# A change to a kernel

A Trainium2 kernel in raw Bass for eight cores. Each change is traced through the code before it is run; then its result is given, and at the end why.

## The inputs

From the reference program:

~~~python
D_MODEL = 4096
BATCH = 4
SEQ = 2048
DEPTH = 1
DEC_BATCH = 128
DEC_SEQ = 4
PAST_LEN = 16384
PAGE_SIZE = 128
N_MEM = 256
D_POOL = 3 * D_MODEL // 8
D_CONV = 3 * D_MODEL // 8
D_XATTN = D_MODEL - D_POOL - D_CONV
N_XHEADS = 4
XHEAD_DIM = D_XATTN // N_XHEADS
POOL_WINDOWS = (2, 4, 8, 16)
N_POOL_GROUPS = len(POOL_WINDOWS)
POOL_GROUP = D_POOL // N_POOL_GROUPS
POOL_STATE = max(POOL_WINDOWS) - 1
CONV_WIDTH = 31
CONV_STATE = CONV_WIDTH - 1
D_IN = 2 * D_POOL + 3 * D_CONV + 2 * D_XATTN
EPS = 1e-6
kernel_name = "pool_conv_memory_hybrid_step"
def setup_inputs(seed: int = 0) -> dict:
    key = jax.random.key(seed)
    ks = jax.random.split(key, 24)
    f32 = jnp.float32
    nrm = lambda k, shape, scale: jax.random.normal(k, shape, f32) * scale
    return {
        "x_prompt": nrm(ks[0], (BATCH, SEQ, D_MODEL), 1.0),
        "mem_prompt": nrm(ks[1], (BATCH, N_MEM, D_MODEL), 1.0),
        "x_sample": nrm(ks[2], (DEC_BATCH, DEC_SEQ, D_MODEL), 1.0),
        "cache_mem_k": nrm(ks[3], (DEPTH, DEC_BATCH, N_MEM, N_XHEADS, XHEAD_DIM), 1.0),
        "cache_mem_v": nrm(ks[4], (DEPTH, DEC_BATCH, N_MEM, N_XHEADS, XHEAD_DIM), 1.0),
        "state_pool": nrm(ks[5], (DEPTH, DEC_BATCH, POOL_STATE, D_POOL), 1.0),
        "state_conv": nrm(ks[6], (DEPTH, DEC_BATCH, CONV_STATE, D_CONV), 0.5),
        "norm_g": 1.0 + nrm(ks[7], (DEPTH, D_MODEL), 0.02),
        "mem_norm_g": 1.0 + nrm(ks[8], (DEPTH, D_MODEL), 0.02),
        "w_in": nrm(ks[9], (DEPTH, D_MODEL, D_IN), D_MODEL ** -0.5),
        "w_mem_k": nrm(ks[10], (DEPTH, D_MODEL, D_XATTN), D_MODEL ** -0.5),
        "w_mem_v": nrm(ks[11], (DEPTH, D_MODEL, D_XATTN), D_MODEL ** -0.5),
        "w_pool": nrm(ks[12], (DEPTH, N_POOL_GROUPS, POOL_GROUP, POOL_GROUP), POOL_GROUP ** -0.5),
        "pool_scale": 1.0 + nrm(ks[13], (DEPTH, D_POOL), 0.02),
        "w_dw": nrm(ks[14], (DEPTH, CONV_WIDTH, D_CONV), CONV_WIDTH ** -0.5),
        "b_dw": nrm(ks[15], (DEPTH, D_CONV), 0.01),
        "conv_ln_g": 1.0 + nrm(ks[16], (DEPTH, D_CONV), 0.02),
        "conv_ln_b": nrm(ks[17], (DEPTH, D_CONV), 0.01),
        "w_pw": nrm(ks[18], (DEPTH, D_CONV, D_CONV), D_CONV ** -0.5),
        "w_out": nrm(ks[19], (DEPTH, D_MODEL, D_MODEL), D_MODEL ** -0.5),
        "final_norm_g": 1.0 + nrm(ks[20], (D_MODEL,), 0.02),
    }
~~~

## The kernel

This version passes the check below. Parts that the changes do not touch are left out, as marked.

~~~python
import contextlib
import collections
import numpy as np
import concourse.bass as bass
import concourse.mybir as mybir
from concourse.bass_utils import run_bass_kernel_spmd
F32 = mybir.dt.float32
BF16 = mybir.dt.bfloat16
AF = mybir.ActivationFunctionType
ALU = mybir.AluOpType
AX = mybir.AxisListType
NCORES = 8
D = 4096
NPR = 1024
NH = 32
NS = 64
NT = NPR + NH + NS
W = NPR + NS
EPS = 1e-6
POOLW = (2, 4, 8, 16)
C_G, C_MG, C_PSC, C_BDW, C_LNG, C_LNB, C_WDW, C_INV, C_END = 0, 32, 64, 76, 88, 100, 112, 484, 548
# ... lines 22 to 38 left out
    ("u", 9, (8,), 291), ("gg", 10, (), 294), ("vv", 10, (), 304), ("u", 10, (), 309), ("u", 11, (), 313), ("ga", 9, (), 316),
    ("ga", 10, (9,), 325), ("gg", 11, (10,), 334), ("vv", 11, (), 343), ("ga", 11, (), 348), ("mix", 11, (), 348),
    ("q", 0, (), 356), ("q", 1, (), 366), ("q", 2, (), 376), ("q", 3, (), 384), ("q", 4, (), 384), ("st", 0, (), 384),
    ("q", 5, (), 384), ("q", 6, (), 384), ("q", 7, (), 384),
)
SCORES = [("s", j // 3) if j % 3 == 1 else ("p", j - (j + 1) // 3) for j in range(12)]
# ... lines 45 to 51 stand in the diff
FINISH = {PLACE[7, t] + (1 if t < 7 else 0): t for t in range(8)}
FINISH[PLACE[7, 9]] = 8
FT = (0, 1, 2, 3, 4, 5, 6)
WO_AT = (10, 11, 12, 0, 1, 2, 3, 4, 5, 6, 7, 8, 9, 10, 0, 1, 2, 3, 4, 5, 6, 8, 9, 10, 7, 0, 1, 2, 3, 4, 5, 6)
WO_ORDER = tuple(range(20)) + (20, 21, 24, 22, 23, 25, 26, 27, 28, 29, 30, 31)
# ... lines 57 to 60 left out
        self.sem, self.known, self.by = sem, known, by
        self.n, self.found = 0, {}
    def up(self, *name):
        assert not name or name not in self.found or self.by > 1, name
        self.n += self.by
        self.found[name] = self.n
        return self.by
    def at(self, *name):
        return self.by if self.known is None else self.known[name]
def build_program(known=None):
    nc = bass.Bass("TRN2", target_bir_lowering=False)
    def din(name, shape):
        return nc.dram_tensor(name, list(shape), F32, kind="ExternalInput").ap()
    def dout(name, shape):
        return nc.dram_tensor(name, list(shape), F32, kind="ExternalOutput").ap()
# ... lines 76 to 91 left out
    y_d = dout("y", [W, D])
# ... lines 93 to 98 left out
    with contextlib.ExitStack() as st:
        ntile = [0]
        def at(name, off, shape, dt):
            ntile[0] += 1
            size = int(np.prod(shape)) * (4 if dt is F32 else 2)
            assert off % 32 == 0 and BASE + off + size <= TOP, (name, off, size, TOP - BASE)
            return nc.alloc_sbuf_tensor_at("%s_%d" % (name, ntile[0]), [128] + list(shape), dt, offset=BASE + off)
        HT = at("HT", 0, [32, NT], BF16)
        HTS = 32 * NT * 2
# ... lines 108 to 110 left out
        IDB = at("IDB", o + 2208, [128], BF16)
        NST = at("NST", o + 2720, [36], F32)
        R = o + 2880
        R_SS = R + 26112
# ... lines 115 to 117 left out
        R_EA = R + 99200
# ... lines 119 to 126 left out
        EU = at("EU", R_AT, [EUW], F32)
        TW = [at("TW", R_AT + 5440 * (1 + i), [EUW], F32) for i in range(2)]
        SGt = at("SGt", R_AT + 10880, [W], F32)
        PL = [at("PL", R_AT + 16320 + 2176 * i, [W], BF16) for i in range(3)]
        WP = at("WP", R_AT + 22848, [3, 384], BF16)
# ... lines 132 to 136 left out
        HM = at("HM", R_YB + 21760, [32, 256], BF16)
        KST = [at("KST", R_END, [256], F32), at("KST", R_YB + 38144, [256], F32)]
        XT = [at("XT", R, [D], F32), at("XT", R + 16384, [D], F32), at("XT", R_AT + 512, [D], F32)]
        XN = [at("XN", R_YB + 4352, [D], BF16), at("XN", R_YB + 13056, [D], BF16)]
# ... lines 141 to 143 left out
        QC = at("QC", R + 78336, [1, W], BF16)
        Q = [QA[:, c, :] for c in range(5)] + [QB[:, 0, :], QB[:, 1, :], QC[:, 0, :]]
        MU = at("MU", R_EA, [W], F32)
        RS = at("RS", R_EA + 4352, [W], F32)
        ONF = at("ONF", R_END, [128], F32)
        LNX = [at("LNX", R_SS + 2176 * LN_ORDER.index(j), [W], BF16) for j in range(12)]
        CCB = [at("CCB", R + 52224 + 2176 * j, [W], BF16) for j in range(12)]
        c_off = [R + 80512] + [R_Q + 2176 * c for c in range(5)] + [R_HI, R_LO]
        CCC = [at("CCC", c_off[c], [W], BF16) for c in range(8)]
        SGB = at("SGB", R + 82688, [W], F32)
        KT = at("KT", R_EA, [8, 256], BF16)
        PB = at("PB", R_EA + 4096, [4, 256], BF16)
# ... lines 156 to 158 left out
        VB = at("VB", R_SS, [2, 1024], BF16)
        SGC = [at("SGC", R_SS + 4096 + 4352 * i, [W], F32) for i in range(2)]
        w_off = [8192 * i for i in range(8)] + [R_SS + 8192 * i for i in range(3)] + [HTS, HTS + 8192]
        WO = [at("wo", off, [8, 512], BF16) for off in w_off]
        XY = [at("XY", off, [512], F32) for off in [R_EA + 2048 * i for i in range(4)] + [R + 82688, R + 84736, 65536, 67584]]
        JK = at("JK", 65536 + 4096, [512], BF16)
        SSQ = at("SSQ", 65536 + 5120, [9, 8], F32)
        SP2 = at("SP2", 65536 + 5568, [8], F32)
        R2 = at("R2", 65536 + 5440, [32], F32)
        MH = at("MH", R + 112256, [128], F32)
        YF = [at("YF", R_SS + 4096 * i, [1024], F32) for i in range(6)]
        FG = at("FG", HTS, [D], F32)
        YC = [at("YC", HTS + 16384 + 4096 * i, [1024], F32) for i in range(2)]
        YQ = [at("YQ", off, [512], F32) for off in (R + 78336, R - 2880)]
        CC = CCA + CCB + CCC
        PZ = [st.enter_context(nc.psum_tensor("pz%d" % i, [128, 1024], F32)) for i in range(3)]
        PS = [st.enter_context(nc.psum_tensor("ps%d" % i, [128, 512], F32)) for i in range(2)]
        PZ16 = [t.bitcast(BF16) for t in PZ]
        PS16 = [t.bitcast(BF16) for t in PS]
        PO = [PZ[i // 2][:, (i % 2) * 512:(i % 2) * 512 + 512] for i in range(6)] + [PS[i][:, :] for i in range(2)]
        TB = [(PZ16[b // 2][:, (b % 2) * 1024:(b % 2) * 1024 + 1024] if b < 6 else PS16[b - 6][:, 0:1024])
              .rearrange("p (k n) -> p k n", k=8) for b in range(8)]
        counts = {}
        def count(name, by):
            counts[name] = Count(st.enter_context(nc.semaphore(name)), None if known is None else known[name], by)
            return counts[name]
        pe, act, dve = count("pe_done", 1), count("act_done", 1), count("dve_done", 1)
        consts_in, ident_in = [count("consts_in%d" % i, 16) for i in range(2)], count("ident_in", 16)
        x_in = [count("x_in%d" % i, 16) for i in range(3)]
        w_loaded = [count("w_in%d" % i, 16) for i in range(NSLOT)]
        wp_in, kt_in, vb_in, fg_in = (count(n, 16) for n in ("wp_in", "kt_in", "vb_in", "fg_in"))
        esa_in, eus_in = count("esa_in", 16), count("eus_in", 16)
        css_out, pss_out, psp_out = count("css_out", 16), count("pss_out", 16), count("psp_out", 16)
        csp_out = [count("csp_out%d" % i, 16) for i in range(2)]
        kst_out = [count("kst_out%d" % i, 16) for i in range(2)]
        y_parked = [count("y_parked%d" % i, 16) for i in range(3)]
        y_back = [count("y_back%d" % i, 16) for i in range(3)]
        wo_in = [count("wo_in%d" % i, 16) for i in range(13)]
        xr_in = [count("xr_in%d" % i, 16) for i in range(8)]
# ... lines 198 to 204 stand in the diff
        last_z, last_s = [None] * 3, [None] * 2
        jobs = []
        def hold(job, z=None, s=None):
            jobs.append(job)
            if z is not None:
# ... lines 210 to 250 left out
        after = {}
        def note(what):
            after.setdefault(len(LOADS) - 1 + NSLOT, []).append(what)
        for kind, i, mixes, _ in MAIN:
            if kind == "k":
                LOADS += [("mk", 2 * i + h) for h in range(2)]
            elif kind == "v":
                LOADS += [("mv", 4 * i + h) for h in range(4)]
            elif kind in FIRST:
# ... lines 260 to 276 left out
        holder = dict(enumerate(po_before))
        queue = collections.deque(sorted(range(8), key=lambda i: jobs.index(po_before[i])))
        bank, bank_before = [], []
        for n, bt in enumerate(ORDER):
            bank.append(queue.popleft())
            bank_before.append(holder[bank[n]])
            holder[bank[n]] = n
            if bt not in HELD:
                queue.append(bank[n])
        def home(n):
            b, t = ORDER[n]
            if (b, t) in HELD:
                return PO[bank[n]]
            if (b, t) not in KEPT:
                return XY[n % 8][:]
            return YC[b // 2][:, 512 * (b % 2):512 * (b % 2) + 512] if b < 4 else YQ[b - 4][:]
        def col(c):
            return CS[:, c:c + 1]
        TILES = [(x_d[128 * i:min(NT, 128 * i + 128), :], min(NT - 128 * i, 128)) for i in range(9)]
        TILES += [(mem_d[0:128, :], 128), (mem_d[128:256, :], 128)]
        SEGS = ((0, 512), (512, 1024), (1024, W))
# ... lines 298 to 303 stand in the diff
                n = LOAD[what]
                tensor.wait_ge(w_loaded[n % NSLOT].sem, w_loaded[n % NSLOT].at(n))
                return slots[n % NSLOT][0:128, 0:k * (2048 // k if k != 12 else 128)].rearrange("p (k n) -> p k n", k=k)
            def z_free(job):
                b = z_before[job]
# ... lines 309 to 316 left out
            def transposes(i, half, banks):
                rows = TILES[i][1]
# ... lines 319 to 323 left out
                for q, b in zip(qs, banks):
                    if 0 < i < 9:
                        tensor.wait_ge(dve.sem, dve.at("ht", i - 1, q))
                    elif i >= 9 and half == 1:
                        tensor.wait_ge(dve.sem, dve.at("ht", i, q + 2))
                    for k in range(8):
                        kc = q * 8 + k
                        ins = tensor.transpose(out=TB[b][:, k, 0:rows], in_=XN[i % 2][0:rows, kc * 128:(kc + 1) * 128],
                                               identity=IDB[0:rows, 0:rows])
                    ins.then_inc(pe.sem, pe.up("tr", i, q))
            def piece(kind, u, p, half):
                view = slot_view(("in", 2 * FIRST[kind] + half), 16)
                tensor.wait_ge(dve.sem, dve.at("ht", 2 * p + 1, 1))
                for k in range(16):
                    kc = half * 16 + k
                    ins = tensor.matmul(PZ[u][:, p * 256:p * 256 + 256], lhsT=view[:, k, :], rhs=HT[:, kc, p * 256:p * 256 + 256],
                                        start=kc == 0, stop=kc == 31)
                return ins
            def unit(kind, i, middle=None):
# ... lines 343 to 345 left out
                for half in range(2):
                    what = ("in", 2 * (FIRST[kind] + i) + half)
                    view = slot_view(what, 16)
                    for k in range(16):
# ... lines 350 to 356 left out
                        for sg, c in todo:
                            if sg < 2:
                                ins = tensor.matmul(PZ[z][:, sg * 512:sg * 512 + 512], lhsT=view[:, c % 16, :],
                                                    rhs=HT[:, c, sg * 512:sg * 512 + 512], start=c == 0, stop=c == 31)
                            else:
                                ins = tensor.matmul(PS[s][:, 0:NT - lo], lhsT=view[:, c % 16, :], rhs=HT[:, c, lo:NT],
                                                    start=c == 0, stop=c == 31)
                    ins.then_inc(pe.sem, pe.up("used", LOAD[what]))
            def mix(j):
# ... lines 366 to 371 left out
                for cc in range(3):
                    for sg, (a, b) in enumerate(SEGS):
                        out = PZ[z][:, a:b] if sg < 2 else PS[s][:, 0:NS]
                        ins = tensor.matmul(out, lhsT=WP[:, cc, dj * 128:(dj + 1) * 128], rhs=PL[cc][:, a:b], start=cc == 0, stop=cc == 2)
                ins.then_inc(pe.sem, pe.up("mix", j))
            def k_unit(c):
                z = zs["k", c]
                z_free(("k", c))
                for half in range(2):
                    view = slot_view(("mk", 2 * c + half), 16)
                    for k in range(16):
                        kc = half * 16 + k
                        ins = tensor.matmul(PZ[z][:, 0:256], lhsT=view[:, k, :], rhs=HM[:, kc, :], start=kc == 0, stop=kc == 31)
                    ins.then_inc(pe.sem, pe.up("used", LOAD["mk", 2 * c + half]))
            def v_unit(v):
                z = zs["v", v]
                z_free(("v", v))
                for q in range(4):
                    view = slot_view(("mv", 4 * v + q), 8)
                    for k in range(8):
                        kc = q * 8 + k
                        for m in range(2):
                            ins = tensor.matmul(PZ[z][:, m * 512:m * 512 + 256], lhsT=HM[:, kc, m * 128:(m + 1) * 128],
                                                rhs=view[:, k, :], start=kc == 0, stop=kc == 31)
                    ins.then_inc(pe.sem, pe.up("used", LOAD["mv", 4 * v + q]))
            def stats():
                tensor.wait_ge(dve.sem, dve.at("ones"))
                for n, src in enumerate((SS, QS)):
# ... lines 400 to 402 left out
                    for sg, (a, b) in enumerate(SEGS):
                        out = PZ[z][:, a:b] if sg < 2 else PS[s][:, 0:NS]
                        ins = tensor.matmul(out, lhsT=ONF[:], rhs=src[:, a:b], start=True, stop=True)
                    ins.then_inc(pe.sem, pe.up("st", n))
            def probs_transposed(j):
# ... lines 408 to 411 left out
                for h in range(4):
                    for mc in range(2):
                        ins = tensor.transpose(out=tv[:, 2 * h + mc, :], in_=PB[:, h, mc * 128:(mc + 1) * 128], identity=IDB[:])
                ins.then_inc(pe.sem, pe.up("tr2", j))
            def scores(j):
# ... lines 417 to 420 left out
                if kind == "p":
# ... lines 422 to 424 left out
                    for h in range(4):
                        for ec in range(2):
                            c = 2 * h + ec
                            ins = tensor.matmul(PZ[z][:, h * 256:(h + 1) * 256], lhsT=Q[c][:, i * 128:(i + 1) * 128], rhs=KT[:, c, :],
# ... lines 429 to 432 left out
                for h in range(4):
                    for ec in range(2):
                        c = 2 * h + ec
                        for jj in range(4):
                            s_ = 4 * i + jj
                            w0 = NPR + (4 * s_ if s_ < 8 else 4 * s_ - 28)
                            ins = tensor.matmul(PZ[z][32 * jj:32 * jj + 32, h * 256:(h + 1) * 256], lhsT=Q[c][:, w0:w0 + 32],
# ... lines 440 to 444 left out
            def pv_sample(q, h):
# ... lines 446 to 449 left out
                for jj in range(2 * h, 2 * h + 2):
                    s_ = 4 * q + jj
                    view = slot_view(("cv", s_), 2)
                    for c in range(8):
                        for mc in range(2):
                            o_ = c * 16 + 4 * jj - 8 * h
                            ins = tensor.matmul(PZ[z][:, o_:o_ + 4], lhsT=view[:, mc, c * 128:(c + 1) * 128],
                                                rhs=PTS[:, 2 * (c // 2) + mc, 4 * s_:4 * s_ + 4], start=mc == 0, stop=mc == 1)
                    ins.then_inc(pe.sem, pe.up("used", LOAD["cv", s_]))
            def pv_prompt(c):
# ... lines 460 to 462 left out
                for mc in range(2):
                    for sg in range(2):
                        ins = tensor.matmul(PZ[z][:, sg * 512:(sg + 1) * 512], lhsT=VB[:, mc, c * 128:(c + 1) * 128],
# ... lines 466 to 477 left out
            for u, kind in enumerate(("gg", "vv")):
                for half in range(2):
                    what = ("in", 2 * FIRST[kind] + half)
                    view = slot_view(what, 16)
                    for k in range(16):
                        kc = half * 16 + k
                        ins = tensor.matmul(PS[u][:, 0:NT - NPR], lhsT=view[:, k, :], rhs=HT[:, kc, NPR:NT], start=kc == 0, stop=kc == 31)
# ... lines 485 to 513 left out
            for j in range(12):
# ... lines 515 to 523 left out
                for kc in range(12):
                    for sg, (a, b) in enumerate(SEGS):
                        out = PZ[z][:, a:b] if sg < 2 else PS[s][:, 0:NS]
                        ins = tensor.matmul(out, lhsT=view[:, kc, :], rhs=LNX[kc][:, a:b], start=kc == 0, stop=kc == 11)
                ins.then_inc(pe.sem, pe.up("used", LOAD["pw", j]))
# ... lines 529 to 542 left out
            def quarters(n, b, t, qs):
                to = OT[t][0]
                for q in qs:
# ... lines 546 to 549 left out
                    for k in range(8):
                        kc = 8 * q + k
                        ins = tensor.matmul(PO[bank[n]], lhsT=CC[kc][:, to:to + 128], rhs=WO[WO_AT[k_]][:, k, :],
                                            start=kc == 0, stop=kc == 31)
                    if t == 7 and b < 6 and b % 2:
                        ins.then_inc(pe.sem, pe.up("wo", k_))
                    elif q == 3:
                        ins.then_inc(pe.sem, pe.up("y", n))
                if t == 7 and b < 6 and b % 2:
                    pe.found["y", n] = pe.n
            def bank_free(n):
                before = bank_before[n]
                if isinstance(before, int):
                    tensor.wait_ge(dve.sem, dve.at("yt", before))
# ... lines 564 to 566 left out
            for n, (b, t) in enumerate(ORDER):
                if n != 1:
                    bank_free(n)
                if t == 9:
                    for q in range(4):
# ... lines 572 to 574 left out
                        for k in range(8):
                            kc = 8 * q + k
                            for h in range(2):
                                ins = tensor.matmul(PO[bank[n]][64 * h:64 * h + 64, :], lhsT=CC[kc][:, NPR:W],
                                                    rhs=WO[WO_AT[4 * (b - 1 + h) + q]][:, k, :], start=kc == 0, stop=kc == 31)
                        ins.then_inc(pe.sem, pe.up("wo", 4 * (b - 1) + q))
                    pe.found["y", n] = pe.n
                elif n == 0:
                    quarters(0, 0, 0, (0, 1, 2))
                    bank_free(1)
                    quarters(1, 0, 1, (0, 1, 2))
                    quarters(0, 0, 0, (3,))
                elif n == 1:
# ... lines 588 to 595 stand in the diff
                rows, xt, xn = TILES[i][1], XT[i % 3], XN[i % 2]
                scalar.wait_ge(x_in[i % 3].sem, x_in[i % 3].at(i))
                if i >= 2:
                    scalar.wait_ge(pe.sem, pe.at("tr", i - 2, 1))
                scalar.activation(out=xn[0:rows, :], in_=xt[0:rows, :], func=AF.Square,
                                  accum_out=NST[0:rows, i:i + 1]).then_inc(act.sem, act.up("xsq", i))
                scalar.wait_ge(act.sem, act.n)
                scalar.activation(out=NST[0:rows, 12 + i:13 + i], in_=NST[0:rows, i:i + 1], func=AF.Sqrt, scale=1.0 / D,
                                  bias=EPS).then_inc(act.sem, act.up("rms", i))
                scalar.wait_ge(dve.sem, dve.at("rstd", i))
                scalar.activation(out=xn[0:rows, 0:2048], in_=xt[0:rows, 0:2048], func=AF.Copy,
                                  scale=NST[0:rows, 24 + i:25 + i]).then_inc(act.sem, act.up("xn", i))
# ... lines 608 to 637 left out
            def take_ga(j):
# ... lines 639 to 641 left out
                scalar.activation(out=SGt[:, NPR:W], in_=PS[s][:, 0:NS], func=AF.Silu).then_inc(act.sem, act.up("s", ("ga", j)))
# ... lines 643 to 680 left out
            def take_probs(j):
# ... lines 682 to 693 left out
                for k in range(8):
                    ins = scalar.copy(out=dv[:, k], in_=sv[:, k])
# ... lines 696 to 709 left out
            for kind, i, _, steps in MAIN:
# ... lines 711 to 725 left out
                elif kind == "q":
                    if i == 5:
                        scalar.wait_ge(dve.sem, dve.at("var"))
                        scalar.activation(out=RS[:], in_=RS[:], func=AF.Sqrt, scale=1.0, bias=EPS).then_inc(act.sem, act.up("std"))
# ... lines 730 to 738 left out
            for j in range(12):
# ... lines 740 to 743 left out
                scalar.activation(out=SGB[:, NPR:W], in_=PS[s][:, 0:NS], func=AF.Silu).then_inc(act.sem, act.up("s", ("gb", j)))
# ... lines 745 to 750 left out
            for c in range(8):
# ... lines 752 to 755 left out
                scalar.activation(out=SGC[b][:, NPR:W], in_=PS[s][:, 0:NS], func=AF.Silu).then_inc(act.sem, act.up("s", ("gc", c)))
# ... lines 757 to 760 left out
            def finish(n):
# ... lines 762 to 764 left out
                if t < 8:
                    scalar.wait_ge(dve.sem, dve.at("sum", t))
                    squares = R2[:, t:t + 1]
                else:
                    scalar.wait_ge(pe.sem, pe.at("halves"))
                    squares = PO[queue[0]][:, 0:1]
                scalar.activation(out=R2[:, 10 + t:11 + t], in_=squares, func=AF.Sqrt, scale=1.0 / D, bias=EPS).then_inc(
                    act.sem, act.up("rms2", t))
                rs = R2[:, 20 + t:21 + t]
                if t == 7:
                    scalar.wait_ge(dve.sem, dve.at("rstd2", t))
                    for i, (y, c0) in enumerate(((YQ[0][:], 2048), (YQ[1][:], 2560), (home(PLACE[6, 7]), 3072))):
                        scalar.activation(out=y, in_=y, func=AF.Copy, scale=rs).then_inc(act.sem, act.up())
                        scalar.wait_ge(act.sem, act.n)
                        scalar.dma_start(out=y_d[896:1024, c0:c0 + 512], in_=y).then_inc(last_out[i].sem, last_out[i].up(0))
# ... lines 780 to 793 stand in the diff
                if n:
                    scalar.wait_ge(act.sem, act.at("ysq", n - 1))
                if t == 9:
                    c = b // 2
                    scalar.activation(out=JK[:], in_=yt, func=AF.Square, accum_out=SP2[:, c:c + 1]).then_inc(act.sem, act.up("ysq", n))
                    finish(n)
                    continue
                scalar.activation(out=JK[:], in_=yt, func=AF.Square, accum_out=SSQ[:, t, b:b + 1]).then_inc(act.sem, act.up("ysq", n))
                finish(n)
        def vector_program():
            vector = nc.vector
            def take_transposed(i, half, banks):
                rows = TILES[i][1]
                dst, gcol, c0 = (HT, C_G, 128 * i) if i < 9 else (HM, C_MG, (i - 9) * 128)
                for q, b in zip(TH[half][0], banks):
                    vector.wait_ge(pe.sem, pe.at("tr", i, q))
                    vector.tensor_tensor(
                        out=dst[:, q * 8:(q + 1) * 8, c0:c0 + rows], in0=TB[b][:, :, 0:rows],
                        in1=CS[:, gcol + q * 8:gcol + q * 8 + 8][:, :, None].broadcast_to([128, 8, rows]), op=ALU.mult).then_inc(
                        dve.sem, dve.up("ht", i, q))
            def norm(i):
                rows = TILES[i][1]
                vector.wait_ge(act.sem, act.at("rms", i))
                vector.reciprocal(out=NST[0:rows, 24 + i:25 + i], in_=NST[0:rows, 12 + i:13 + i]).then_inc(dve.sem, dve.up("rstd", i))
                vector.wait_ge(dve.sem, dve.n)
                vector.tensor_scalar(out=XN[i % 2][0:rows, 2048:4096], in0=XT[i % 3][0:rows, 2048:4096], scalar1=NST[0:rows, 24 + i:25 + i],
                                     scalar2=None, op0=ALU.mult).then_inc(dve.sem, dve.up("xn", i))
            def unit_done(kind, i):
                vector.wait_ge(pe.sem, pe.at("used", LOAD["in", 2 * (FIRST[kind] + i) + 1]))
            def take_vv(j):
# ... lines 824 to 826 left out
                vector.tensor_tensor(out=EA[b][:, 0:NH], in0=PS[s][:, 0:NH], in1=EA[b][:, 0:NH], op=ALU.mult).then_inc(dve.sem, dve.up())
                vector.wait_ge(esa_in.sem, esa_in.at(j))
                vector.tensor_tensor(out=ESA[:, :, 30:34], in0=PS[s][:, NH:NH + NS].rearrange("p (s r) -> p s r", s=16),
                                     in1=SGS[b][:].rearrange("p (s r) -> p s r", s=16), op=ALU.mult).then_inc(dve.sem, dve.up("s", ("vv", j)))
                vector.tensor_tensor(out=EA[b][:, NH:], in0=PZ[z][:, :], in1=EA[b][:, NH:], op=ALU.mult).then_inc(
# ... lines 832 to 834 left out
                ys = YB[j][:, NPR:W].rearrange("p (s r) -> p s r", s=16)
# ... lines 836 to 840 left out
                for t_ in range(4):
                    vector.wait_ge(dve.sem, dve.at("s", ("vv", j)) if t_ == 0 else dve.n)
                    vector.tensor_tensor(out=tmp, in0=ESA[:, :, t_:t_ + 31], in1=CS[:, wc:wc + 31][:, None, :].broadcast_to([128, 16, 31]),
                                         op=ALU.mult).then_inc(dve.sem, dve.up("esa", j) if t_ == 3 else dve.up())
                    vector.wait_ge(dve.sem, dve.n)
                    vector.tensor_reduce(out=ys[:, :, t_:t_ + 1], in_=tmp, axis=AX.X, op=ALU.add).then_inc(dve.sem, dve.up())
                vector.wait_ge(dve.sem, dve.n)
                vector.tensor_scalar(out=ys, in0=ys, scalar1=col(C_BDW + j), scalar2=None, op0=ALU.add).then_inc(dve.sem, dve.up("ys", j))
            def conv(j, k):
                b = j % 2
                wc = C_WDW + j * 31
                if k < TAPS:
                    for h in range(2):
                        o_ = YB[j][:, h * 512:(h + 1) * 512]
                        i_ = EA[b][:, 2 + k + h * 512:2 + k + h * 512 + 512]
                        if k == 0:
                            vector.wait_ge(dve.sem, dve.at("z", ("vv", j)))
                            vector.tensor_scalar(out=o_, in0=i_, scalar1=col(wc), scalar2=col(C_BDW + j), op0=ALU.mult, op1=ALU.add).then_inc(
# ... lines 859 to 877 left out
            def take_u(j):
# ... lines 879 to 884 left out
                src = EU
                for l in range(1, g + 2):
# ... lines 887 to 892 left out
                    src = TW[l % 2]
# ... lines 894 to 975 left out
            for kind, i, mixes, steps in MAIN:
# ... lines 977 to 987 left out
                elif kind == "u":
                    take_u(i)
                elif kind == "mix":
                    take_mix(i)
                elif kind == "st":
# ... lines 993 to 995 left out
                elif kind == "q" and i == 5:
# ... lines 997 to 1001 left out
                elif kind == "q" and i == 6:
                    for j in LN_ORDER[2:]:
                        layer_norm(j)
            for j in range(12):
# ... lines 1006 to 1008 left out
                vector.tensor_tensor(out=CCB[j][:, NPR:W], in0=PS[s][:, 0:NS], in1=SGB[:, NPR:W], op=ALU.mult).then_inc(
                    dve.sem, dve.up("s", ("pw", j)))
                vector.tensor_tensor(out=CCB[j][:, 0:NPR], in0=PZ[z][:, :], in1=SGB[:, 0:NPR], op=ALU.mult).then_inc(
# ... lines 1012 to 1014 left out
            for c in range(8):
# ... lines 1016 to 1019 left out
                vector.tensor_tensor(out=CCC[c][:, NPR:W], in0=OS[:, c, :], in1=SGC[b][:, NPR:W], op=ALU.mult).then_inc(dve.sem, dve.up())
                vector.wait_ge(pe.sem, pe.at("pv", c))
                vector.tensor_tensor(out=CCC[c][:, 0:NPR], in0=PZ[z][:, :], in1=SGC[b][:, 0:NPR], op=ALU.mult).then_inc(
                    dve.sem, dve.up("z", ("pv", c)))
            def root(t):
                vector.wait_ge(act.sem, act.at("rms2", t))
# ... lines 1026 to 1059 stand in the diff
                vector.wait_ge(pe.sem, pe.at("y", n))
                vector.wait_ge(xr_in[n % 8].sem, xr_in[n % 8].at(n))
                vector.tensor_tensor(out=home(n), in0=PO[bank[n]], in1=XY[n % 8][:], op=ALU.add).then_inc(dve.sem, dve.up("yt", n))
                if (b, t) == (6, 0):
                    vector.wait_ge(fg_in.sem, fg_in.at(0))
# ... lines 1065 to 1071 stand in the diff
                            vector.tensor_tensor(out=y, in0=y, in1=FG[64 * h:64 * h + 64, c0:c0 + 512], op=ALU.mult).then_inc(
# ... lines 1073 to 1079 stand in the diff
                if n in FINISH:
                    if FINISH[n] == 8:
                        finish_samples()
                    else:
                        finish_tile(FINISH[n])
        def gpsimd_program():
# ... lines 1086 to 1099 left out
            for k in range(4, len(LOADS)):
# ... lines 1101 to 1103 left out
                for what, i in after.get(k, ()):
# ... lines 1105 to 1107 left out
                    elif what == "kt":
# ... lines 1109 to 1112 left out
                    elif what == "vb":
# ... lines 1114 to 1117 left out
            for k in WO_ORDER:
                if k in (1, 2):
                    gpsimd.wait_ge(pe.sem, pe.at("used", LOAD["in", 2 * (FIRST["gc"] + 4 + k) + 1]))
                elif k in (3, 7):
                    gpsimd.wait_ge(pe.sem, pe.at("used", LOAD["in", 2 * (FIRST["gc"] + 7) + (k == 7)]))
                elif k == 11:
                    gpsimd.wait_ge(dve.sem, dve.at("z", ("pv", 7)))
                elif k > 12:
# ... lines 1126 to 1135 stand in the diff
                    gpsimd.wait_ge(yt_out[n % 8].sem, yt_out[n % 8].at(n))
                gpsimd.dma_start(out=YF[m % 6][:], in_=y_d[128 * t:128 * t + 128, p * 1024:(p + 1) * 1024]).then_inc(
                    yf_in[m % 6].sem, yf_in[m % 6].up(m))
        def sync_program():
            sync = nc.sync
            def x_load(i):
                src, rows = TILES[i]
# ... lines 1143 to 1145 left out
                sync.dma_start(out=XT[i % 3][0:rows, :], in_=src).then_inc(x_in[i % 3].sem, x_in[i % 3].up(i))
# ... lines 1147 to 1174 left out
            def xr_load(n):
                if n >= len(ORDER):
                    return
                b, t = ORDER[n]
                xr, sem = XY[n % 8], xr_in[n % 8]
                if n >= 8:
                    sync.wait_ge(act.sem, act.at("ysq", n - 8))
                    if ORDER[n - 8] not in KEPT + HELD:
# ... lines 1183 to 1189 left out
            def yf_store(m):
                t, p = FT[m // 3], m % 3
                sync.wait_ge(dve.sem, dve.at("yf", m))
                sync.dma_start(out=y_d[128 * t:128 * t + 128, p * 1024:(p + 1) * 1024], in_=YF[m % 6][:]).then_inc(
                    yf_out[m % 6].sem, yf_out[m % 6].up(m))
            def yt_store(n, c0):
                t = ORDER[n][1]
                sync.dma_start(out=y_d[128 * t:128 * t + 128, c0:c0 + 512], in_=XY[n % 8][:]).then_inc(yt_out[n % 8].sem, yt_out[n % 8].up(n))
# ... lines 1198 to 1211 left out
            for kind, i, _, steps in MAIN:
                for j, k in conv_steps(done, steps):
                    if k == TAPS and j < 3:
                        sync.wait_ge(dve.sem, dve.at("conv", j, TAPS - 1))
                        sync.dma_start(out=y_d[128 * j:128 * j + 128, 0:W], in_=YB[j][:]).then_inc(y_parked[j].sem, y_parked[j].up(j))
# ... lines 1217 to 1219 left out
                elif kind == "u":
                    stores_u(i)
                elif kind == "k":
                    sync.wait_ge(act.sem, act.at("z", ("k", i)))
                    sync.dma_start(out=mk_d[i], in_=KST[i % 2][:]).then_inc(kst_out[i % 2].sem, kst_out[i % 2].up(i))
                elif kind == "v":
# ... lines 1226 to 1229 left out
                elif kind == "mix":
                    sync.wait_ge(dve.sem, dve.at("z", ("mix", 11)))
                    for j in range(3):
                        sync.wait_ge(y_parked[j].sem, y_parked[j].at(j))
                        sync.dma_start(out=YF3[j][:], in_=y_d[128 * j:128 * j + 128, 0:W]).then_inc(y_back[j].sem, y_back[j].up(j))
# ... lines 1235 to 1238 left out
            for n, (b, t) in enumerate(ORDER):
                if n == PLACE[1, 0]:
                    sync.wait_ge(pe.sem, pe.at("wo", 2))
                    sync.dma_start(out=FG[:], in_=fg_d).then_inc(fg_in.sem, fg_in.up(0))
                xr_load(n + 3)
                if b < 6 and t < 7:
                    sync.wait_ge(dve.sem, dve.at("yt", n))
                    yt_store(n, 512 * b)
                if n not in FINISH:
# ... lines 1248 to 1273 stand in the diff
        gpsimd_program()
        sync_program()
        for c in counts.values():
            for engine in (nc.tensor, nc.scalar, nc.vector, nc.gpsimd, nc.sync):
                engine.wait_ge(c.sem, c.n)
    return nc, {name: c.found for name, c in counts.items()}
def _host_inputs(inp):
# ... lines 1281 to 1290 left out
    def tiled(w, kk, n):
        k, c = w.shape
# ... lines 1293 to 1332 left out
def kernel(**inputs):
# ... lines 1334 to 1339 left out
    R = res.results
# ... lines 1341 to 1363 left out
~~~

## The check

Each version is built for the chip and then run in the instruction-level simulator with its race detector on. The run must end, and the outputs must be finite and agree with the reference within bounds. A version can fail by a data race, a semaphore race, a deadlock, NaN or inf, wrong values, a read of memory that it has not written, or a refusal by the build. The simulator fills memory that was never written with NaN and refuses most reads of bytes that still belong to an earlier tile.

## Change 1, to the kernel above

~~~diff
--- before.py
+++ after.py
@@ -45,7 +45,7 @@
 ACT_READS = ("gg", "u", "ga", "k", "v", "q", "gb", "gc", "tr", "pvs")
 PIECES = {3: ((0, 0),), 4: ((1, 0),), 5: ((0, 1),), 6: ((1, 1),), 7: ((0, 2), (1, 2)), 8: ((0, 3), (1, 3))}
 ORDER = [(b, t) for b in range(6) for t in (((9,) if b % 2 else ()) + tuple(range(8)))]
-ORDER += [(6, 0), (6, 1), (7, 0), (7, 1), (6, 2), (7, 2)] + [(b, t) for t in range(3, 8) for b in (6, 7)] + [(7, 9)]
+ORDER += [(b, t) for t in range(8) for b in (6, 7)] + [(7, 9)]
 PLACE = {bt: n for n, bt in enumerate(ORDER)}
 KEPT = tuple((b, 7) for b in range(6))
 HELD = ((1, 9), (3, 9), (5, 9))
@@ -198,7 +198,7 @@
         yt_out = [count("yt_out%d" % i, 16) for i in range(8)]
         yf_in = [count("yf_in%d" % i, 16) for i in range(6)]
         yf_out = [count("yf_out%d" % i, 16) for i in range(6)]
-        last_out = [count("last_out%d" % i, 16) for i in range(5)]
+        last_out = [count("last_out%d" % i, 16) for i in range(4)]
         kept_out = count("kept_out", 16)
         zs, ss = {}, {}
         z_before, s_before = {}, {}
@@ -298,6 +298,10 @@
         LO = {"gg": NPR, "vv": NPR, "u": NPR + 16, "ga": NPR + NH, "q": NPR + NH, "gb": NPR + NH, "gc": NPR + NH}
         OT = [(128 * i, 128 * i, 128) for i in range(8)] + [(NPR, NPR + NH, NS)]
         TH = (((2, 3), (4, 5)), ((0, 1), (6, 7)))
+        def pair_store(engine, sem, c, src):
+            for h in range(2):
+                c0 = 1024 * c + 512 * h
+                engine.dma_start(out=y_d[NPR:W, c0:c0 + 512], in_=src[64 * h:64 * h + 64, :]).then_inc(sem.sem, sem.up("pair", c, h))
         def tensor_program():
             tensor = nc.tensor
             def slot_view(what, k):
@@ -588,8 +592,11 @@
                     quarters(1, 0, 1, (3,))
                 else:
                     quarters(n, b, t, (0, 1, 2, 3))
-            tensor.wait_ge(dve.sem, dve.at("sum", 8))
-            tensor.matmul(PO[queue[0]][:, 0:1], lhsT=MH[:], rhs=SP2[:, 4:5], start=True, stop=True).then_inc(pe.sem, pe.up("halves"))
+            tensor.wait_ge(dve.sem, dve.at("mh"))
+            for c in range(4):
+                tensor.wait_ge(act.sem, act.at("ysq", PLACE[2 * c + 1, 9]))
+                ins = tensor.matmul(PO[queue[0]][:, 0:1], lhsT=MH[:], rhs=SP2[:, c:c + 1], start=c == 0, stop=c == 3)
+            ins.then_inc(pe.sem, pe.up("halves"))
         def scalar_program():
             scalar = nc.scalar
             def norm(i):
@@ -780,14 +787,11 @@
                 elif t == 8:
                     scalar.wait_ge(dve.sem, dve.at("rstd2", t))
                     for i in range(2):
-                        f = YF[3 + i]
                         scalar.wait_ge(yf_out[3 + i].sem, yf_out[3 + i].at(15 + i))
-                        scalar.activation(out=f[:, 0:512], in_=home(PLACE[HELD[i]]), func=AF.Copy, scale=rs).then_inc(act.sem, act.up())
-                        scalar.wait_ge(act.sem, act.n)
-                        for h in range(2):
-                            c0 = 1024 * i + 512 * h
-                            scalar.dma_start(out=y_d[NPR:W, c0:c0 + 512], in_=f[64 * h:64 * h + 64, 0:512]).then_inc(
-                                last_out[3 + i].sem, last_out[3 + i].up(0))
+                        scalar.activation(out=YF[3 + i][:, 0:512], in_=home(PLACE[HELD[i]]), func=AF.Copy, scale=rs).then_inc(
+                            act.sem, act.up("pair", i))
+                    scalar.wait_ge(act.sem, act.at("pair", 1))
+                    pair_store(scalar, last_out[3], 1, YF[4][:, 0:512])
             for n, (b, t) in enumerate(ORDER):
                 yt = home(n)
                 scalar.wait_ge(dve.sem, dve.at("yt", n))
@@ -1026,34 +1030,43 @@
                 vector.reciprocal(out=R2[:, 20 + t:21 + t], in_=R2[:, 10 + t:11 + t]).then_inc(dve.sem, dve.up("rstd2", t))
                 vector.wait_ge(dve.sem, dve.n)
                 return R2[:, 20 + t:21 + t]
-            def scaled(y, rs, c0, a, b, name):
-                vector.scalar_tensor_tensor(out=y[a:b, :], in0=y[a:b, :], scalar=rs[a:b, :], in1=FG[a:b, c0:c0 + y.shape[1]],
+            def scaled(y, rs, c0, name):
+                vector.scalar_tensor_tensor(out=y[:, :], in0=y[:, :], scalar=rs, in1=FG[:, c0:c0 + y.shape[1]],
                                             op0=ALU.mult, op1=ALU.mult).then_inc(dve.sem, dve.up(*name))
             def finish_tile(t):
+                if t == 7:
+                    pieces(6, (0,))
                 vector.wait_ge(act.sem, act.at("ysq", PLACE[7, t]))
                 vector.tensor_reduce(out=R2[:, t:t + 1], in_=SSQ[:, t, :], axis=AX.X, op=ALU.add).then_inc(dve.sem, dve.up("sum", t))
+                if t == 7:
+                    pieces(6, (1,))
                 rs = root(t)
                 if t == 7:
                     for p in range(2):
                         vector.tensor_scalar(out=YC[p][:], in0=YC[p][:], scalar1=rs, scalar2=None, op0=ALU.mult).then_inc(
                             dve.sem, dve.up("yc", p))
                 else:
-                    scaled(home(PLACE[6, t]), rs, 3072, 0, 128, ("y6", t))
-                scaled(home(PLACE[7, t]), rs, 3584, 0, 128, ("y7", t))
-                if t < 7:
-                    pieces(t, rs)
-            def pieces(t, rs):
-                for p in range(3):
+                    scaled(home(PLACE[6, t]), rs, 3072, ("y6", t))
+                scaled(home(PLACE[7, t]), rs, 3584, ("y7", t))
+                if t == 7:
+                    pieces(6, (2,))
+                if t < 6:
+                    pieces(t, (0, 1, 2))
+            def pieces(t, ps):
+                rs = R2[:, 20 + t:21 + t]
+                for p in ps:
                     m = 3 * FT.index(t) + p
                     vector.wait_ge(yf_in[m % 6].sem, yf_in[m % 6].at(m))
-                    scaled(YF[m % 6], rs, 1024 * p, 0, 128, ("yf", m))
+                    scaled(YF[m % 6], rs, 1024 * p, ("yf", m))
             def finish_samples():
-                vector.wait_ge(act.sem, act.at("ysq", PLACE[7, 9]))
-                vector.tensor_reduce(out=SP2[:, 4:5], in_=SP2[:, 0:4], axis=AX.X, op=ALU.add).then_inc(dve.sem, dve.up("sum", 8))
+                y = YF[5][:, 512:1024]
+                vector.wait_ge(yf_out[5].sem, yf_out[5].at(17))
+                for h in range(2):
+                    rows = slice(64 * h, 64 * h + 64)
+                    vector.tensor_tensor(out=y[rows, :], in0=home(PLACE[7, 9])[rows, :], in1=FG[rows, 3072 + 512 * h:3584 + 512 * h],
+                                         op=ALU.mult).then_inc(dve.sem, dve.up())
                 rs = root(8)
-                for h in range(2):
-                    scaled(home(PLACE[7, 9]), rs, 3072 + 512 * h, 64 * h, 64 * h + 64, ("pair", 3, h))
-                vector.wait_ge(yf_out[5].sem, yf_out[5].at(17))
+                vector.tensor_scalar(out=y, in0=y, scalar1=rs, scalar2=None, op0=ALU.mult).then_inc(dve.sem, dve.up("pair", 3))
                 vector.tensor_scalar(out=YF[5][:, 0:512], in0=home(PLACE[5, 9]), scalar1=rs, scalar2=None, op0=ALU.mult).then_inc(
                     dve.sem, dve.up("pair", 2))
             for n, (b, t) in enumerate(ORDER):
@@ -1065,7 +1078,7 @@
                     vector.wait_ge(act.sem, act.at("ysq", PLACE[5, 7]))
                     for y, c0, c1 in ((YC[0], 0, 1024), (YC[1], 1024, 2048), (YQ[0], 2048, 2560), (YQ[1], 2560, 3072)):
                         vector.tensor_tensor(out=y[:], in0=y[:], in1=FG[:, c0:c1], op=ALU.mult).then_inc(dve.sem, dve.up("kept", c0))
-                elif (b, t) == (6, 1):
+                elif (b, t) == (7, 0):
                     for i, bt in enumerate(HELD):
                         for h in range(2):
                             y, c0 = home(PLACE[bt])[64 * h:64 * h + 64, :], 1024 * i + 512 * h
@@ -1073,7 +1086,7 @@
                                 dve.sem, dve.up("held", i, h))
                     for h in range(2):
                         vector.tensor_tensor(out=MH[:, 64 * h:64 * h + 64], in0=IDB[:, 0:64], in1=IDB[:, 64:128], op=ALU.add).then_inc(
-                            dve.sem, dve.up())
+                            dve.sem, dve.up(*(("mh",) if h else ())))
                 elif (b, t) == (6, 7):
                     vector.wait_ge(act.sem, act.at("ysq", n))
                     vector.tensor_tensor(out=home(n), in0=home(n), in1=FG[:, 3072:3584], op=ALU.mult).then_inc(dve.sem, dve.up("y6", 7))
@@ -1126,10 +1139,11 @@
                     gpsimd.wait_ge(pe.sem, pe.at("wo", max(x for x in range(k) if WO_AT[x] == WO_AT[k])))
                 gpsimd.dma_start(out=WO[WO_AT[k]][:].rearrange("p k n -> p (k n)"), in_=w_out_d[k]).then_inc(
                     wo_in[WO_AT[k]].sem, wo_in[WO_AT[k]].up(k))
-            gpsimd.wait_ge(pe.sem, pe.at("wo", 23))
             for m in range(21):
                 t, p = FT[m // 3], m % 3
-                if m >= 6:
+                if m < 6:
+                    gpsimd.wait_ge(pe.sem, pe.at("wo", 21 + m // 2))
+                else:
                     gpsimd.wait_ge(yf_out[m % 6].sem, yf_out[m % 6].at(m - 6))
                 for b in (2 * p, 2 * p + 1):
                     n = PLACE[b, t]
@@ -1248,26 +1262,29 @@
                     continue
                 t = FINISH[n]
                 if t == 8:
-                    for h in range(2):
-                        sync.wait_ge(dve.sem, dve.at("pair", 3, h))
-                        sync.dma_start(out=y_d[NPR:W, 3072 + 512 * h:3584 + 512 * h], in_=XY[n % 8][64 * h:64 * h + 64, :]).then_inc(
-                            kept_out.sem, kept_out.up(2 + h))
+                    sync.wait_ge(dve.sem, dve.at("pair", 3))
+                    pair_store(sync, kept_out, 3, YF[5][:, 512:1024])
+                    sync.wait_ge(act.sem, act.at("pair", 0))
+                    pair_store(sync, kept_out, 0, YF[3][:, 0:512])
                     sync.wait_ge(dve.sem, dve.at("pair", 2))
-                    for h in range(2):
-                        sync.dma_start(out=y_d[NPR:W, 2048 + 512 * h:2560 + 512 * h], in_=YF[5][64 * h:64 * h + 64, 0:512]).then_inc(
-                            kept_out.sem, kept_out.up(4 + h))
+                    pair_store(sync, kept_out, 2, YF[5][:, 0:512])
                     continue
                 if t < 7:
                     sync.wait_ge(dve.sem, dve.at("y6", t))
                     yt_store(PLACE[6, t], 3072)
                 else:
+                    yf_store(18)
+                    yf_store(19)
                     for p in range(2):
                         sync.wait_ge(dve.sem, dve.at("yc", p))
-                        sync.dma_start(out=y_d[896:1024, 1024 * p:1024 * p + 1024], in_=YC[p][:]).then_inc(kept_out.sem, kept_out.up(p))
+                        sync.dma_start(out=y_d[896:1024, 1024 * p:1024 * p + 1024], in_=YC[p][:]).then_inc(kept_out.sem, kept_out.up("yc", p))
                 sync.wait_ge(dve.sem, dve.at("y7", t))
                 yt_store(PLACE[7, t], 3584)
-                for p in range(3 if t < 7 else 0):
-                    yf_store(3 * FT.index(t) + p)
+                if t < 6:
+                    for p in range(3):
+                        yf_store(3 * FT.index(t) + p)
+                elif t == 7:
+                    yf_store(20)
         tensor_program()
         scalar_program()
         vector_program()
~~~

### Trace

1. Hunks in order.
   - `ORDER`: the tail becomes (6,t),(7,t) pairs, then (7,9). This shifts `PLACE` and `FINISH`, and with them the bank and the `XY[n % 8]` slot of (6,1) and (7,0).
   - `last_out`: five semaphores become four.
   - `pair_store`: a new helper for two DMAs of one sample pair.
   - Tensor end: one matmul after "sum",8 becomes four accumulating matmuls into `PO[queue[0]][:, 0:1]`, after waits on "mh" and "ysq".
   - Scalar `finish(8)`: scales into `YF[3]` and `YF[4]`, and stores pair 1 itself.
   - Vector: `scaled` takes whole tiles, `pieces(6)` moves into `finish_tile(7)`, and `finish_samples` multiplies into `YF[5][:, 512:1024]` before `root(8)`.
   - Vector loop: the HELD work moves to (7,0), and "mh" is named.
   - GpSimd: the first six YF loads wait on wo 21..23 separately.
   - Sync: the sample stores and `yf_store(18..20)` are reordered.

2. `ORDER` numbers. Blocks b=0..5 hold 8+9+8+9+8+9 = 51 entries, so (6,0)=51, (7,0)=52, (6,1)=53, and so on to (7,6)=64, (6,7)=65, (7,7)=66, (7,9)=67. `FINISH` is 53:0, 55:1, ... 65:6, 66:7, 67:8, with no key used twice.

3. Can sync block on its own later store? `xr_load(n + 3)` needs the store of n-5. Entry 51 is stored in iteration 53 and needed by `xr_load(59)` in iteration 56. Entry 59 is stored in 61 and needed by `xr_load(67)` in 64. Each store precedes its need, so no cycle arises here.

4. YF loads. `WO` slots 8, 9, 10 lie at R_SS + 0, 8192 and 16384. `YF[i]` lies at R_SS + 4096*i, so YF0/1 cover slot 8, YF2/3 slot 9 and YF4/5 slot 10. In `WO_AT` the last users of those slots are k = 21, 22, 23. `pe.at("wo", 21 + m // 2)` gives 21,21,22,22,23,23, and those increments sit at (5,7). The finer wait matches byte for byte.

5. `pieces(6)`. m = 18, 19, 20 use YF0, YF1, YF2. Their loads wait on `yf_out[m % 6].at(m - 6)`, stores 12..14, which sync issues in iteration 61. `rs` is `R2[:, 26:27]`, which `root(6)` wrote and fenced with `vector.wait_ge(dve.sem, dve.n)`. The sync order 18, 19, yc, y7, 20 follows vector's own order, so the pair neither deadlocks nor reads early.

6. "mh" and `MH`. The vector writes both halves of `MH` at n=52 and names the second "mh". Vector completions are counted in order by dve, and tensor waits for that count. The HELD banks read there were written by yt 42 at the latest. At (6,0) the vector waited for act "ysq" of (5,7), which stands behind those yt counts.

7. The halves matmuls: is `PO[queue[0]]` free? Three of eight banks are held, so five rotate. `bank[67]` is `bank[62]`, and at the end `queue[0]` is the bank of n=63, (6,6). `bank_free(67)` waits for `dve.at("yt", 62)`. The first new matmul then waits only for "mh" (n=52) and ysq of (1,9). The c=1 and c=2 waits name (3,9) and (5,9), equally early. Only c=3 waits for ysq 67, which follows yt 67.
   Thus matmul c=0 writes column 0 of a bank that vector reads in `in0=PO[bank[n]]` for n=63, with no printed wait covering yt 63. The removed `dve.at("sum", 8)` had covered it. The 64 matmuls of (7,9) probably outlast that read, but duration is not an order. The Trainium skill's PSUM page states that a TensorE write and a VectorE access to one bank and quadrant must be semaphore-guarded. Lines 564 to 566 and 572 to 574 are unseen. This stands as a race on the printed lines.

8. `SP2` itself: column c is written by the t == 9 activation with `c = b // 2`, giving 0..3 for b = 1, 3, 5, 7. Each matmul waits for that ysq, so nothing unwritten is read. Flags are start at c=0 and stop at c=3, with fp32 into PSUM.

9. `finish_samples`, neighbour check at n=67. The vector issues `tensor_tensor(out=home(n), in0=PO[bank[n]], in1=XY[n % 8][:], ...)`, counted as yt 67. Here `home(67)` is `XY[3]`. The branches (6,0), (7,0), (6,7) do not match (7,9), so control goes to `finish_samples()`.
   Its first wait is `yf_out[5].at(17)`, a DMA store of tile 5 issued in sync iteration 63. Then `in0=home(PLACE[7, 9])[rows, :]` reads `XY[3]`. Does anything wait for yt 67 between the two? The old first line, `vector.wait_ge(act.sem, act.at("ysq", PLACE[7, 9]))`, did so through scalar's wait on yt. It was removed, and no `vector.wait_ge(dve.sem, dve.n)` replaces it. The yf_out wait concerns a store that does not depend on yt 67.

10. Does the vector queue alone close it? The Trainium skill's VectorE page says that the drain between operations does not make a same-engine read-after-write safe, and that AWS's compiler treats one as needing a semaphore. The kernel elsewhere fences exactly this: at (6,7) it waits for ysq n before multiplying `home(n)`, and `root` waits for `dve.n`. So the write and both half reads (h=0 and h=1) are unordered, on every schedule.

11. The rest of `finish_samples`. `y` is written twice by half, then `root(8)` waits for `dve.n`, which covers both before the scaling. `YF[5][:, 0:512]` is disjoint from `y`. Each half multiply has operands on the same 64 rows, so the quadrants match. `YF[3]` and `YF[4]` wait for yf_out 15 and 16 in the scalar program. Each pair store waits for its own "pair" count. These are orderly.

12. Names: `kept_out` uses ("yc", p) and ("pair", c, h), and multi-DMA counts are allowed by `self.by > 1`. The printed lines wait on that total only at the end.

13. Ranking. The unfenced vector read of `XY[3]` after yt 67 is certain by construction. The PSUM bank of n=63 under matmul c=0 is a second unordered pair in the same tail. Both are accesses that no semaphore orders, and no deadlock or build refusal was found ahead of them. The race detector is expected to report a data race.

Verdict before the run: it fails with a data race (chance of passing: 4 in 100).

### Result

The version failed with a data race.

~~~text
PsumBankConflict: PSUM bank conflict (core 0): PE WRITE(pz1) and the earlier DVE READ(pz1) both use PSUM bank 3, partitions 0-31, and nothing orders them: the earlier instruction is DVE instruction #1323 and engine PE is only synchronized with DVE instructions through #1322.
Prior Instruction I-16479 : DVE TensorTensor out=[dt.float32@XY_134_176_set:[[512, 128], [1, 512]]] in=[dt.float32@pz1_set+512:[[1024, 128], [1, 512]], dt.float32@XY_134_176_set:[[512, 128], [1, 512]]] op=AluOpType.add  update:S[dve_done]++1
Current Instruction I-12891 :  PE Matmult out=[dt.float32@pz1_set+512:[[1024, 128], [1, 1]]] in=[dt.float32@SP2_137_179_set:[[8, 128], [1, 1]], dt.float32@MH_139_181_set:[[128, 128], [1, 128]]] start_tensor_calc=True stop_tensor_calc=False tile_size=(128, 128) tile_position=(0, 0) 
~~~

## Trying a fix

Step 7 found this: DVE #1323 is the "yt" add of n=63 into `XY[7]` (XY_134), reading PO[3] (pz1+512), and PE, ordered through #1322, "yt" 62, writes there at c=0. The patch waits for the bank's last holder, and fences the `XY[3]` reads of step 9.

~~~diff
--- before.py
+++ after.py
@@ -594,4 +594,5 @@
                     quarters(n, b, t, (0, 1, 2, 3))
             tensor.wait_ge(dve.sem, dve.at("mh"))
+            tensor.wait_ge(dve.sem, dve.at("yt", holder[queue[0]]))
             for c in range(4):
                 tensor.wait_ge(act.sem, act.at("ysq", PLACE[2 * c + 1, 9]))
@@ -1061,4 +1062,5 @@
             def finish_samples():
                 y = YF[5][:, 512:1024]
+                vector.wait_ge(dve.sem, dve.at("yt", PLACE[7, 9]))
                 vector.wait_ge(yf_out[5].sem, yf_out[5].at(17))
                 for h in range(2):
~~~

`holder[queue[0]]` is 63, so PE cannot open the sum before DVE has read that bank; vector reaches "yt" 63 without needing the halves, so no cycle arises. The second wait orders both `XY[3]` reads after their writer. Neither wait adds a count or a byte. The remaining risk is a third fault behind these, likely in left-out lines around the shifted `ORDER`, or a `holder` rebound there. Chance of passing: 87 in 100.

The patched version passed the check.

The run confirms that the patched version, which was not run on a chip, passes. It does not prove the `XY[3]` fence, which no run tested alone. Both waits cure missing order and keep the whole change. The halves matmuls for c=0 to 2 give up only a start before add 63, and that wait makes "mh" redundant. In `finish_samples`, waiting again for "ysq" of `PLACE[7, 9]` would also order the read, with more order than needed.

## Why change 1 failed

The rule is the message's "nothing orders them". The Trainium skill's PSUM page likewise requires semaphore guards by bank and quadrant. Before the change, the wait for "sum" 8 followed add 67 in vector's order and so covered the read of the reused bank.

On a chip, overlap would raise a PSUM collision, but 64 matmuls of (7,9) lie between, so harm is unclear and not run.

The trace in hindsight. The forecast was right, and step 7 decided it.

Step 13 names two unordered pairs, and the bank pair is the one that the run reported. Matmul c=0 needs nothing after PE's own (7,9) work, while add 67 must wait for that work.

Step 7's doubt about unseen waits is settled by "only synchronized with DVE instructions through #1322". Steps 9 and 10's second fault was likely real but no message names it; the patched version adds the missing wait.

To carry over. When one wait on a late result is replaced by several finer waits, list the earlier accesses that the old wait covered, including reads of the PSUM bank being reused, and check that each access now behind a finer wait is still ordered after those it conflicts with.
